# A change to a kernel

A Trainium2 kernel in raw Bass. Each change is traced through the code before it is run; then its result is given, and at the end why.

## The inputs

From the reference program:

~~~python
D_MODEL = 2048
BATCH = 1
SEQ = 256
DEPTH = 1
CTX_LEN = 256
GRID_W = 64
EPS = 1e-6
F32 = jnp.float32
S5_WIDTH = D_MODEL // 2
S5_GROUP = 16
S5_GROUPS = S5_WIDTH // S5_GROUP
S5_STATE = 64
SCAN_CHUNK = 128
LRU_WIDTH = D_MODEL // 2
LRU_HEADS = 16
LRU_BLOCK = LRU_WIDTH // LRU_HEADS
LRU_C = 8.0
CONV_W = 4
CONV_PAD_LO = (CONV_W - 1) // 2
CONV_PAD_HI = CONV_W - 1 - CONV_PAD_LO
N_KEYS = 128
N_EXPERTS = N_KEYS * N_KEYS
PEER_HEADS = 8
PEER_TOPK = 16
PEER_DKEY = 256
PEER_HALF = PEER_DKEY // 2
TOKEN_BLOCK = 128
IN_WIDTH = S5_WIDTH + 2 * LRU_WIDTH + 2 * D_MODEL
kernel_name = 'hybrid_s5_rglru_peer_dit'
~~~

The reference program's inputs, by name, type and shape:

~~~text
x: float32 [1, 256, 2048]
c: float32 [1, 2048]
ctx: float32 [1, 256, 2048]
c_ctx: float32 [2048]
w_ada: float32 [1, 2048, 12288]
b_ada: float32 [1, 12288]
g_norm1: float32 [1, 2048]
w_in: float32 [1, 2048, 7168]
s5_a_re: float32 [1, 2, 64, 64]
s5_a_im: float32 [1, 2, 64, 64]
s5_log_dt: float32 [1, 2, 64]
s5_b_re: float32 [1, 2, 64, 64, 16]
s5_b_im: float32 [1, 2, 64, 64, 16]
s5_c_re: float32 [1, 2, 64, 16, 64]
s5_c_im: float32 [1, 2, 64, 16, 64]
s5_d: float32 [1, 1024]
s5_w_glu: float32 [1, 1024, 1024]
lru_conv_w: float32 [1, 4, 1024]
lru_conv_b: float32 [1, 1024]
lru_lambda: float32 [1, 2, 1024]
lru_w_r: float32 [1, 2, 16, 64, 64]
lru_b_r: float32 [1, 2, 1024]
lru_w_i: float32 [1, 2, 16, 64, 64]
lru_b_i: float32 [1, 2, 1024]
w_proj_a: float32 [1, 1024, 2048]
w_proj_b: float32 [1, 1024, 2048]
w_out: float32 [1, 2048, 2048]
g_norm2: float32 [1, 2048]
peer_w_query: float32 [1, 2048, 2048]
peer_sub_keys: float32 [1, 2, 128, 128]
peer_u: float32 [1, 16384, 2048]
peer_v: float32 [1, 16384, 2048]
g_final: float32 [2048]
~~~

## The kernel

This version passes the check below. Parts that the changes do not touch are left out, as marked.

~~~python
from contextlib import ExitStack
import numpy as np
import concourse.bass as bass
from concourse import mybir
F32 = mybir.dt.float32
U32 = mybir.dt.uint32
ALU = mybir.AluOpType
ACT = mybir.ActivationFunctionType
AX = mybir.AxisListType
P = 128
D = 2048
T = 256
KD = D // P
W = D // 2
KW = W // P
GRID_W = 64
ROWS = T // GRID_W
EPS = 1e-6
LRU_C = 8.0
CONV = 4
G, H, N, Q = 64, 16, 64, 8
NC = 2 * T // Q
NL = T // Q
GS = 4
NSTAGE = G // GS
NLAG = 2 * Q - 1
COLS = 256
FIRST_CHUNKS = (1, 0)
LATE_CHUNKS = (2, 3, 4, 5)
NB = 6
NG8 = KD // 2
# ... lines 32 to 40 left out
TWO_PI_1 = 6.28125
TWO_PI_2 = float(np.float32(round((2 * np.pi - TWO_PI_1) * 2 ** 21) / 2 ** 21))
TWO_PI_3 = float(2 * np.pi - TWO_PI_1 - TWO_PI_2)
PI = float(np.nextafter(np.float32(np.pi), np.float32(0)))
MAGIC = 1.5 * 2 ** 23
LOWEST = -3.0e38
def build(nc, t):
    ctx = ExitStack()
    with ctx:
        def sb(name, shape, dt=F32, stack=ctx):
            return stack.enter_context(nc.sbuf_tensor(name, shape, dt))[(slice(None),) * len(shape)]
        def sem(name):
            return ctx.enter_context(nc.semaphore(name))
        gates_dram = nc.dram_tensor("gates_dram", (2 * KD, P, T), F32, kind="Internal").ap()
        mods_dram = nc.dram_tensor("mods_dram", (2, 6 * D), F32, kind="Internal").ap()
        u_dram = nc.dram_tensor("u_dram", (KW, P, Q, NC), F32, kind="Internal").ap()
        y_dram = nc.dram_tensor("y_dram", (Q, H, G, NL), F32, kind="Internal").ap()
        w_ring = sb("w_ring", [P, RING, UK, COLS])
        ident = sb("ident", [P, P])
        mT = sb("mT", [P, KD, T])
        nT = sb("nT", [P, KD, 2 * T])
# ... lines 62 to 70 left out
        unit_done, ada_used, last_used = sem("unit_done"), sem("ada_used"), sem("late_used")
# ... lines 72 to 165 left out
        def load_unit(eng, u):
            src, slot, freed, _ = units[u]
            if freed is not None:
                eng.wait_ge(freed[0], freed[1])
            dst = w_ring[:, slot]
            if len(src.shape) == 2:
                dst = row_view(dst)
# ... lines 173 to 184 left out
def stepper(eng, s):
    count = {}
    def link(ins, signal=None):
        x = s if signal is None else signal
        count[id(x)] = count.get(id(x), 0) + 1
        ins.then_inc(x, 1)
        eng.wait_ge(x, count[id(x)])
    return link
def last_unit(v, unit, u, total, scol, k, used):
# ... lines 194 to 196 left out
    else:
        ins = v.scalar_tensor_tensor(total, w, scol[:, k, 0:1], total, ALU.mult, ALU.add)
    ins.then_inc(used[0], 1)
    v.wait_ge(used[0], used[1])
def mixer(nc, t, ctx, sem, w_ring, ident, mT, nT, scol, notfirst, units, load_unit, unit, places, acc_full, acc_free,
          unit_done, ada_used, late_sems, fin_full, fin_used, mods_dram, u_dram, y_dram, gates_dram):
    ada_at, last_at, pair_at, glu_at, fin_at, fin_count = places
    last_used, last_sum, mod_free, mods_out, vec_in = late_sems
    with ExitStack() as st:
        def sb(name, shape, dt=F32):
            return st.enter_context(nc.sbuf_tensor(name, shape, dt))[(slice(None),) * len(shape)]
        ps = st.enter_context(nc.psum_tensor("ps", [P, 8, 512], F32))[:, :, :]
# ... lines 209 to 211 left out
        pcol = sb("pcol", [P, 88])
        bcol = sb("bcol", [P, 48])
        mcol = sb("mcol", [P, 2, KD, 2])
        sel = sb("sel", [P, 2])
# ... lines 216 to 228 stand in the diff
        sm = sb("sm", [P, 20, G])
        pP = sb("pP", [P, 2, G, Q])
        pwq = sb("pwq", [P, 2, G, Q])
        kzero = sb("kzero", [H, G, H])
        Cc = sb("Cc", [P, 2, G, H])
        Bb = sb("Bb", [P, 2, G, H])
        eb = sb("eb", [P, 2, G, 8])
        ea = sb("ea", [P, 2, G, 8])
        dT = sb("dT", [H, G])
        big = sb("big", [P, 14656])
        xt = [big[:, i * D:(i + 1) * D] for i in range(4)]
        cnat = big[:, 4 * D:4 * D + 2 * KW * P].rearrange("p (r g n) -> p r g n", r=2, g=KW)
        anat = big[0:G, 4 * D + 2048:4 * D + 2048 + 256].rearrange("p (r n) -> p r n", r=2)
        dnat = big[0:G, 4 * D + 2304:4 * D + 2320]
        btmp = big[:, 4 * D + 2320:4 * D + 2320 + 2 * G * H].rearrange("p (r g h) -> p r g h", r=2, g=G)
        pw = big[:, 12560:12560 + 2 * 9 * G].rearrange("p (r g j) -> p r g j", r=2, g=G)
        o = [0]
        def take(n):
            o[0] += n
            return big[:, o[0] - n:o[0]]
        vraw = take(2 * 512).rearrange("p (b n) -> p b n", b=2)
        xc = take(4 * 512).rearrange("p (b n) -> p b n", b=4)
        rt = take(6 * 512).rearrange("p (b d n) -> p b d n", b=3, d=2)
        ig = take(6 * 512).rearrange("p (b d n) -> p b d n", b=3, d=2)
# ... lines 253 to 255 left out
        M = take(3 * 2 * GS * Q * H).rearrange("p (b r g n h) -> p b r g n h", b=3, r=2, g=GS, n=Q)
        Mt = take(GS * Q * H).rearrange("p (g n h) -> p g n h", g=GS, n=Q)
# ... lines 258 to 264 stand in the diff
        Ssb = take(2 * GS * NC).rearrange("p (r g c) -> p r g c", r=2, g=GS)
        Sr = take(2 * GS * NC).rearrange("p (r g c) -> p r g c", r=2, g=GS)
        St = take(2 * GS * NC).rearrange("p (r g c) -> p r g c", r=2, g=GS)
        Rt = take(2 * 2 * GS * NC).rearrange("p (b r g c) -> p b r g c", b=2, r=2, g=GS)
        Hs = take(2 * 2 * GS * NL).rearrange("p (b r g c) -> p b r g c", b=2, r=2, g=GS)
# ... lines 270 to 279 stand in the diff
              [mflat[:, i * D:i * D + 2 * NBC] for i in range(2)] +
              [big[:, i * 2 * NBC:(i + 1) * 2 * NBC] for i in range(5)] + [big[:, 4 * D:4 * D + 2 * NBC]]]
        w_in = t["w_in"].rearrange("a (k p) n -> a p k n", p=P)[0]
        o[0] = 0
        z5 = mT[:, KW:KD, :].rearrange("p k (s c) -> p k s c", s=Q)
        sg = take(2 * T).rearrange("p (b n) -> p b n", b=2)
        ya = take(KW * T).rearrange("p (k n) -> p k n", k=KW)
# ... lines 287 to 299 stand in the diff
        bb_ready, kz_full, kz_done = sem("bb_ready"), sem("kz_full"), sem("kz_done")
        gst_out, sgate_in = [sem("gst_out0"), sem("gst_out1")], [sem("sgate_in0"), sem("sgate_in1")]
        gt_done = sem("gt_done")
        labs, lexp, sp_done = sem("labs"), sem("lexp"), sem("sp_done")
# ... lines 304 to 310 stand in the diff
        u_out, u_in = sem("u_out"), sem("u_in")
        m_done, pb_done, k_full, x_full, pt_done = (sem("m_done"), sem("pb_done"), sem("k_full"),
# ... lines 313 to 318 left out
        s5_setup, ssb_read = sem("s5_setup"), sem("ssb_read")
        k_copied, mi_done, rot_done = sem("k_copied"), sem("mi_done"), sem("rot_done")
# ... lines 321 to 333 left out
                bank_of += [(fin_bank[p, x][0], 3 * p + x + 1) for x in range(2)]
        NFIRST, NLATE = len(FIRST_CHUNKS), len(LATE_CHUNKS)
# ... lines 336 to 342 stand in the diff
            for i in range(Q):
                sp.dma_start(Tz[i * H:(i + 1) * H, s % 2], kv[0:H, :, (Q - 1 - i) * H:(2 * Q - 1 - i) * H])\
                  .then_inc(t_in[s % 2], 16)
        @block.sync
        def _(sp):
            crow_v = crow[:, :]
            sp.dma_start(crow_v[0:KD], t["c"].rearrange("a (k p) -> (a k) p", p=P)).then_inc(crow_in, 16)
            sp.dma_start(crow_v[KD:2 * KD], t["c_ctx"].rearrange("(k p) -> k p", p=P)).then_inc(crow_in, 16)
            for i in range(2, 4):
                sp.dma_start(xt[i], t["x"][0, (i - 2) * P:(i - 1) * P, :]).then_inc(x_in[i], 16)
            sp.dma_start(mrow[0:32], t["b_ada"][0, 0:2 * D].rearrange("(k p) -> k p", p=P)).then_inc(mrow_in, 16)
            sp.dma_start(mrow[32:48], t["g_norm1"].rearrange("a (k p) -> (a k) p", p=P)).then_inc(mrow_in, 16)
            sp.dma_start(prow[0:32], t["lru_conv_w"].rearrange("a w (k p) -> (a w k) p", p=P)).then_inc(rows_in, 16)
            sp.dma_start(prow[32:40], t["lru_conv_b"].rearrange("a (k p) -> (a k) p", p=P)).then_inc(rows_in, 16)
            sp.dma_start(prow[40:56], t["lru_lambda"].rearrange("a d (k p) -> (a d k) p", p=P)).then_inc(rows_in, 16)
            sp.dma_start(prow[56:72], t["lru_b_r"].rearrange("a d (k p) -> (a d k) p", p=P)).then_inc(rows_in, 16)
            sp.dma_start(prow[72:88], t["lru_b_i"].rearrange("a d (k p) -> (a d k) p", p=P)).then_inc(rows_in, 16)
            for u in range(RING):
                load_unit(sp, u)
            for u in range(RING, NUNITS_HERE + RING):
                s, x = divmod(u - STAGE_UNITS, 3)
                if x == 0 and 2 <= s < NSTAGE + 2:
                    toeplitz(sp, s - 2)
                load_unit(sp, u)
# ... lines 367 to 374 stand in the diff
                pool.dma_start(anat[:, r, :].rearrange("g (d n) -> g d n", d=2),
                               t[name].rearrange("a d g n -> g (a d) n")).then_inc(s5_in, 16)
            for d in range(2):
# ... lines 378 to 397 stand in the diff
                    .then_inc(mods_out, 16)
            pool.wait_ge(acc_free, V0 + NB)
            link(pool.memset(mod_rows[:], 0.0))
            load_bias(0)
            for r, name in enumerate(("s5_b_re", "s5_b_im")):
                for d in range(2):
                    pool.dma_start(Bb[d * N:(d + 1) * N, r], t[name][0, d].rearrange("g n h -> n g h"))\
                        .then_inc(b_in, 16)
            def store_mods(q):
                pool.wait_ge(mod_free, NG8 + q + 1)
                at = LATE_CHUNKS[q] * D
                pool.dma_start(mods_dram[0, at:at + D].rearrange("(j n) -> j n", j=4), mod_rows[0:P:32])\
                    .then_inc(mods_out, 16)
            for k in range(KW):
                pool.wait_ge(acc_free, U0 + k + 1)
                pool.dma_start(u_dram[k], zu[:, k % 2]).then_inc(u_out, 16)
                pool.wait_ge(u_out, 16 * (k + 1))
            for s in range(Q):
                for g in range(GS):
                    src = u_dram[:, :, s, :].rearrange("k (a b h) c -> b h (k a) c", h=H, b=GS)[g]
# ... lines 418 to 421 left out
            def build_pb(s):
                g = slice(s * GS, (s + 1) * GS)
                pr, pi = (pP[:, r, g, :].unsqueeze(3).to_broadcast([P, GS, Q, H]) for r in range(2))
# ... lines 425 to 441 left out
            def rotations(s):
# ... lines 443 to 455 left out
                for r in range(2):
                    ins = pool.tensor_tensor(Rt[:, s % 2, r], notfirst[:].unsqueeze(1).to_broadcast([P, GS, NC]),
                                             sm[:, 11, g].unsqueeze(2).to_broadcast([P, GS, NC]), ALU.mult)
                    if r == 0:
                        link(ins)
# ... lines 461 to 467 stand in the diff
                pool.wait_ge(acc_free, S0 + 2 * s + 2)
# ... lines 469 to 496 left out
            for c in range(D // COLS):
# ... lines 498 to 503 left out
                if 4 <= c < 7:
                    r, src = vectors[c - 4]
                    pool.dma_start(vec[:, r], src.to_broadcast([P, D])).then_inc(vec_in[r], 16)
# ... lines 507 to 509 left out
        def _(act):
            link = stepper(act, act_s)
            for i in range(2):
                act.dma_start(xt[i], t["ctx"][0, i * P:(i + 1) * P, :]).then_inc(x_in[i], 16)
            def load_w6(g):
# ... lines 515 to 576 stand in the diff
                for d in range(2):
                    act.wait_ge(et_done, 4 * k + d + 1)
                    act.activation(rt[:, b, d, :], rt[:, b, d, :], ACT.Tanh, scale=sp8[:, 8 * d + k:8 * d + k + 1])\
                        .then_inc(et_done, 1)
            def roots(k):
                act.wait_ge(q_ready, k + 1)
                for d in range(2):
                    act.activation(rt[:, k % 3, d, :], rt[:, k % 3, d, :], ACT.Sqrt).then_inc(sq_done, 1)
            for i in range(2 * KW):
                act.wait_ge(acc_full, V0 + i + 1)
                src = ps[:, acc_bank(V0 + i), :]
                if i < KW:
                    if 2 <= i < NB:
                        act.wait_ge(conv_done, i - 1)
                    dst = vraw[:, i % 2] if i < NB else raw2[:, i % 2]
# ... lines 592 to 611 left out
            def evac_kst(s):
# ... lines 613 to 621 stand in the diff
                act.activation(kst[0:H, :, Q - 1, :], kzero[:, s * GS:(s + 1) * GS, :], ACT.Copy).then_inc(k_copied, 1)
            def evac_s(s):
# ... lines 624 to 628 left out
                act.activation(o_[0:N], v[0:N], ACT.Copy).then_inc(ssb_done, 1)
                for h_ in range(2):
                    c = slice(h_ * NL, (h_ + 1) * NL)
                    act.activation(o_[N:P, :, c], v[N:P, :, c][:, :, ::-1], ACT.Copy).then_inc(ssb_done, 1)
            def evac_yt(s):
# ... lines 634 to 636 left out
                act.activation(yT, ps[:, 7, 0:P], ACT.Copy).then_inc(yt_done, 1)
# ... lines 638 to 678 left out
            act.wait_ge(h_done, NSTAGE * 4)
            for k in range(KW):
# ... lines 681 to 683 left out
                act.activation(sg[:, k % 2], ps[:, k % 2, 0:T], ACT.Sigmoid).then_inc(acc_free, 1)
        @block.vector
        def _(v):
            link = stepper(v, dve)
# ... lines 688 to 690 left out
            def step(ins):
                link_base[0] += 1
                ins.then_inc(dve, 1)
# ... lines 694 to 708 stand in the diff
            v.wait_ge(tr_setup, 3)
# ... lines 710 to 737 stand in the diff
                step(tt(o_re, ar, br, ALU.mult))
# ... lines 739 to 821 left out
            EM, R1, CM, CS, XR, XI, CR, CI, DEN = 10, 11, 12, 13, 14, 15, 16, 17, 18
            setup = parameters()
            for g in range(NG8):
                v.wait_ge(sel_done, g + 1)
                ks = slice(2 * g, 2 * g + 2)
                for c in range(2):
                    bias = bcol[:, 16 * (1 - c) + 2 * g:16 * (1 - c) + 2 * g + 2].unsqueeze(2).to_broadcast([P, 2, 2])
                    step(tt(mcol[:, c, ks, :], ps[:, 1, 4 * c:4 * c + 4].rearrange("p (k r) -> p k r", r=2), bias,
                            ALU.add))
                stt(mcol[:, 0, ks, :], mcol[:, 0, ks, :], 1.0,
                    bcol[:, 32 + 2 * g:34 + 2 * g].unsqueeze(2).to_broadcast([P, 2, 2]), ALU.add, ALU.mult)\
# ... lines 833 to 841 stand in the diff
                pass
            def conv(k):
                v.wait_ge(acc_free, V0 + k + 1)
                if k >= 4:
                    v.wait_ge(g_full, 4 * (k - 3))
                src, dst = (vraw if k < NB else raw2)[:, k % 2], xc[:, k % 4]
# ... lines 848 to 867 left out
            def scans(k):
# ... lines 869 to 878 left out
                tt(yl[:, k], rt[:, b, 0, T:2 * T], rt[:, b, 1, T:2 * T], ALU.add).then_inc(lru_done, 1)
# ... lines 880 to 882 left out
            for k in range(KW):
                q_of(k)
# ... lines 885 to 901 stand in the diff
                    v.wait_ge(ada_used, KD * (NFIRST + 1))
                else:
# ... lines 904 to 914 stand in the diff
                c_r, c_i = (Cc[:, r, g, :].unsqueeze(2).to_broadcast([P, GS, Q, H]) for r in range(2))
# ... lines 916 to 922 left out
                tt(M[:, b, 1], M[:, b, 1], Mt, ALU.subtract).then_inc(m_done, 1)
                v.wait_ge(m_done, s + 1)
            def state_scan(s):
# ... lines 926 to 945 left out
                for lo, hi, d in ((0, N, 1), (N, P, -1)):
                    h_ = Hs[lo:hi, s % 2]
                    tt(h_[:, 0, :, ::d], gc[lo:hi, 0], gs[lo:hi, 1], ALU.subtract).then_inc(h_done, 1)
                    tt(h_[:, 1, :, ::d], gc[lo:hi, 1], gs[lo:hi, 0], ALU.add).then_inc(h_done, 1)
                v.wait_ge(h_done, 4 * s + 4)
            for k in range(KW):
# ... lines 952 to 954 left out
                   gk.rearrange("p (r w) -> p r w", w=GRID_W), ALU.mult).then_inc(gt_done, 1)
# ... lines 956 to 961 stand in the diff
                w = row_view(unit(v, last_at[k]))
                for n, (total, lo, hi) in enumerate(sums):
# ... lines 964 to 967 left out
                    if n < len(sums) - 1:
                        step(ins)
# ... lines 970 to 975 stand in the diff
                    state_scan(s - 1)
                if s + 1 < NSTAGE:
# ... lines 978 to 982 left out
            v.wait_ge(y_full, NSTAGE)
# ... lines 984 to 1013 left out
        def _(pe):
# ... lines 1015 to 1036 left out
            def group_unit(g, x):
                if x == 0 and g >= 1:
                    pe.wait_ge(mod_free, g)
                w = unit(pe, ada_at[4 * g + x])
                ada_n[0] += 1
                c, half = divmod(x, 2)
                for k in range(UK):
                    j = k % 4
                    last = pe.matmul(ps[32 * j:32 * j + 32, 0, c * COLS:(c + 1) * COLS], scol[:, half * UK + k, :],
                                     w[:, k, :], start=(half == 0 and k < 4), stop=(half == 1 and k >= 4))
                last.then_inc(ada_used, 1)
            def group_columns(g):
# ... lines 1049 to 1054 stand in the diff
                    last = pe.matmul(ps[:, 1, 2 * x:2 * x + 2], part[:, g % 2, x * P:(x + 1) * P], sel[:],
                                     start=True, stop=True)
                last.then_inc(sel_done, 1)
            def front_product(g, m):
                kb, b = divmod(m, NB)
                k = 2 * g + kb
# ... lines 1061 to 1068 stand in the diff
                    last.then_inc(acc_full, 1)
                elif m == 2 * NB - 1:
                    last.then_inc(w6_used, 1)
            def columns(a, lo, hi, spots=((), ())):
                w = [unit(pe, u) for u in pair_at[a // 2]]
                for j in range(2):
# ... lines 1075 to 1082 left out
                        for _ in range(spots[j].count(k)):
                            late_unit()
# ... lines 1085 to 1163 stand in the diff
                                last.then_inc(k_full, 1)
                pe.wait_ge(pb_done, s + 1)
# ... lines 1166 to 1172 left out
            def s5_states(s):
                pe.wait_ge(pt_done, s + 1)
                pe.wait_ge(u_in, 16 * Q * GS)
# ... lines 1176 to 1199 left out
            def s5_out_rows(s):
                pe.wait_ge(yt_done, s + 1)
                pe.transpose(ps[:, 7, P:2 * P], yT, ident[:]).then_inc(y_tr, 1)
            def fin(c, x):
                bank, used = fin_bank[c, x]
# ... lines 1205 to 1211 stand in the diff
                    pe.wait_ge(mod_free, NG8 + 2)
                else:
                    pe.wait_ge(ysb_done, NSTAGE)
# ... lines 1215 to 1230 left out
            def last_rows(q):
# ... lines 1232 to 1236 left out
                for j in range(4):
                    at = slice(j * 512, (j + 1) * 512)
# ... lines 1239 to 1285 left out
        def sb(name, shape, dt=F32):
            return st.enter_context(nc.sbuf_tensor(name, shape, dt))[(slice(None),) * len(shape)]
        ps = st.enter_context(nc.psum_tensor("ps2", [P, 8, 512], F32))[:, :, :]
# ... lines 1289 to 1481 left out
            def step(ins):
                n[0] += 1
                ins.then_inc(dve3, 1)
                v.wait_ge(dve3, n[0])
# ... lines 1486 to 1756 left out
~~~

## The check

Each version is built for the chip and then run in the instruction-level simulator with its race detector on. The run must end, and the outputs must be finite and agree with the reference within bounds. A version can fail by a data race, a semaphore race, a deadlock, NaN or inf, wrong values, a read of memory that it has not written, or a refusal by the build. The simulator fills memory that was never written with NaN and refuses most reads of bytes that still belong to an earlier tile. The race detector takes semaphore waits and drains, with what follows from them, as order. Queue order serves between TensorE's matmuls and transposes, except in the row-tile case below; on another engine it does not order a compute instruction's write after an earlier compute instruction's read, whatever the distance. It also counts as data races, when nothing orders them, two engines on one PSUM bank and 32-partition quadrant, reads included; two matmuls from different row tiles of one tiling mode into one bank and quadrant; and two Pool instructions in which different Q7 cores both read or both write the same 16 partitions, the cores being counted from each operand's start partition. A wait on an engine's compute instruction covers its earlier compute instructions. Most reads of SBUF or PSUM bytes last written under another tensor's name are refused, padding included.

## Change 1, to the kernel above

~~~diff
--- before.py
+++ after.py
@@ -216,13 +216,11 @@
         xss = sb("xss", [P, 8])
         lsm = sb("lsm", [P, 8, 16])
         sp8 = sb("sp8", [P, 16])
-        bd = mT[:, 0:KW, :].rearrange("p t (x c) -> p t x c", x=2)
-        bd2 = mT[:, KW:KD, :].rearrange("p t (x c) -> p t x c", x=2)
+        bd = mT[:, KW:KD, :].rearrange("p k (d x c) -> p k d x c", d=2, x=2)
         yl = mT[:, 0:KW, :]
         zu = sb("zu", [P, 2, Q, NC])
-        last_c = sb("last_c", [P, 256])
+        last_c = sb("last_c", [P, 320])
         U = nT[:, :, 0:T].rearrange("p k (g c) -> p k g c", g=GS)
-        sqt = nT.rearrange("p k n -> p (k n)")[:, 0:D]
         part = zu.rearrange("p b s c -> p b (s c)")
         gst = sb("gst", [P, 2, 2, T])
         raw2 = gst.rearrange("p b x n -> p b (x n)")
@@ -258,7 +256,7 @@
         PB = take(2 * GS * P).rearrange("p (r g s h) -> p r g s h", r=2, g=GS, s=Q)
         PBt = take(GS * P).rearrange("p (g s h) -> p g s h", g=GS, s=Q)
         PT = take(2 * 2 * GS * P).rearrange("p (b r g n) -> p b r g n", b=2, r=2, g=GS)
-        kst = take(GS * NLAG * H).rearrange("p (g n h) -> p g n h", g=GS, n=NLAG)
+        kst = take(GS * 2 * Q * H).rearrange("p (g n h) -> p g n h", g=GS, n=2 * Q)
         Tz = take(2 * GS * P).rearrange("p (b g n) -> p b g n", b=2, g=GS)
         rot = take(2 * 2 * GS * NC).rearrange("p (b x g c) -> p b x g c", b=2, x=2, g=GS)
         rtmp = take(GS * NC).rearrange("p (g c) -> p g c", g=GS)
@@ -270,10 +268,14 @@
         ysb = take(2 * GS * NL).rearrange("p (b g c) -> p b g c", b=2, g=GS)
         yT = take(P)
         assert o[0] <= 14656, o
-        sums = [(zu.rearrange("p b s c -> p (b s c)"), 0, 1024), (big[:, 13888:14656], 1024, 1792),
-                (last_c[:, :], 1792, 2048)]
+        sums = [(zu.rearrange("p b s c -> p (b s c)"), 0, 1024), (big[:, 13952:14656], 1024, 1728),
+                (last_c[:, :], 1728, 2048)]
         fin_sum = big[:, 8192:8192 + D]
-        diagx = Bb.rearrange("p r g h -> p (r g h)")[:, 0:4 * P].rearrange("p (i n) -> p i n", i=4)
+        bflat = Bb.rearrange("p r g h -> p (r g h)")
+        diagx = bflat[:, 0:4 * P].rearrange("p (i n) -> p i n", i=4)
+        rstd_row = bflat[:, 4 * P:8 * P]
+        ones = bflat[:, 8 * P:9 * P]
+        sqt = Cc.rearrange("p r g h -> p (r g h)")
         mflat = mT.rearrange("p k n -> p (k n)")
         NBC = NB * P
         w6 = [x.rearrange("p (k n) -> p k n", k=2) for x in
@@ -287,13 +289,14 @@
         yb = take(KW * T).rearrange("p (k n) -> p k n", k=KW)
         sgate = take(2 * 2 * 512).rearrange("p (b x n) -> p b x n", b=2, x=2)
         mt2 = take(2 * 512).rearrange("p (x n) -> p x n", x=2)
-        id0, id_ready = sem("id0"), sem("id_ready")
+        id_ready = sem("id_ready")
         x_in = [sem(f"x_in{i}") for i in range(4)]
         crow_in, rows_in, s5_in, b_in = sem("crow_in"), sem("rows_in"), sem("s5_in"), sem("b_in")
-        bd_zero, bd_in = sem("bd_zero"), sem("bd_in")
+        bd_in = sem("bd_in")
         silu_sig, silu_done, tr_setup, cols_done = sem("silu_sig"), sem("silu_done"), sem("tr_setup"), sem("cols_done")
         tr_s5 = sem("tr_s5")
         ss_done, ms_done, rstd_done, diagx_done = sem("ss_done"), sem("ms_done"), sem("rstd_done"), sem("diagx_done")
+        rstd_full, rstd_ready, ones_ready = sem("rstd_full"), sem("rstd_ready"), sem("ones_ready")
         dt_done, re_done, tanh_done, th_done, sin_done = (sem("dt_done"), sem("re_done"), sem("tanh_done"),
                                                            sem("th_done"), sem("sin_done"))
         sel_done, nt_raw = sem("sel_done"), sem("nt_raw")
@@ -304,7 +307,7 @@
         w6_in = [sem(f"w6_in{i}") for i in range(4)]
         w6_used, sel_ready, setup_read = sem("w6_used"), sem("sel_ready"), sem("setup_read")
         mrow_in, norm_ready, scol_zero = sem("mrow_in"), sem("norm_ready"), sem("scol_zero")
-        nt_tr, nt_ctx, nt_lat = sem("nt_tr"), sem("nt_ctx"), sem("nt_lat")
+        nt_tr, nt_scaled, nt_done = sem("nt_tr"), sem("nt_scaled"), sem("nt_done")
         conv_done, g_full, g_sig, et_done, q_ready, sq_done, lru_done = (
             sem("conv_done"), sem("g_full"), sem("g_sig"), sem("et_done"), sem("q_ready"), sem("sq_done"),
             sem("lru_done"))
@@ -336,7 +339,7 @@
         def acc_bank(a):
             return 2 + a if a < NB else a % 2
         def toeplitz(sp, s):
-            sp.wait_ge(k_copied, 3 * s + 3)
+            sp.wait_ge(k_copied, 5 * s + 5)
             if s >= 2:
                 sp.wait_ge(y_full, s - 1)
             kv = kst.rearrange("p g n h -> p g (n h)")
@@ -367,8 +370,7 @@
         @block.gpsimd
         def _(pool):
             link = stepper(pool, pool_s)
-            pool.memset(ident[:], 0.0).then_inc(id0, 1)
-            pool.wait_ge(id0, 1)
+            link(pool.memset(ident[:], 0.0))
             pool.affine_select(out=ident[:], in_=ident[:], compare_op=ALU.not_equal, fill=1.0, base=0,
                                pattern=[[-1, P]], channel_multiplier=1).then_inc(id_ready, 1)
             for r, name in enumerate(("s5_a_re", "s5_a_im")):
@@ -378,20 +380,18 @@
                 src = t["s5_log_dt"][0, d:d + 1, :].to_broadcast([N, G])
                 pool.dma_start(sm[d * N:(d + 1) * N, 0, :], src).then_inc(s5_in, 16)
             pool.dma_start(dnat, t["s5_d"].rearrange("a (g h) -> (a g) h", h=H)).then_inc(s5_in, 16)
+            pool.wait_ge(ada_used, 9)
             for r, name in enumerate(("s5_c_re", "s5_c_im")):
                 for d in range(2):
                     pool.dma_start(cnat[:, r, :, d * N:(d + 1) * N],
                                    t[name][0, d].rearrange("(k g) h n -> (g h) k n", g=8)).then_inc(s5_in, 16)
             pool.wait_ge(w6_used, 2)
-            pool.memset(mT[:], 0.0).then_inc(bd_zero, 1)
-            pool.wait_ge(bd_zero, 1)
             pool.wait_ge(ada_used, NFIRST * KD - 2)
-            for d, dst in enumerate((bd, bd2)):
+            for d in range(2):
                 for x, name in enumerate(("lru_w_r", "lru_w_i")):
                     src = t[name][0, d].rearrange("(k e) i j -> e i k j", e=2)
                     for e in range(2):
-                        pool.dma_start(dst[e * 64:(e + 1) * 64, :, x, e * 64:(e + 1) * 64], src[e])\
-                            .then_inc(bd_in, 16)
+                        pool.dma_start(bd[e * 64:(e + 1) * 64, :, d, (x + e) % 2, :], src[e]).then_inc(bd_in, 16)
             def load_bias(q):
                 at = LATE_CHUNKS[q] * D
                 pool.dma_start(mod_rows[0:P:32], t["b_ada"][0, at:at + D].rearrange("(j n) -> j n", j=4))\
@@ -461,7 +461,7 @@
                     else:
                         ins.then_inc(rot_done, 1)
                         pool.wait_ge(rot_done, s + 1)
-            pool.wait_ge(s5_setup, 4)
+            pool.wait_ge(s5_setup, 8)
             pool.wait_ge(bb_ready, 2)
             pool.wait_ge(lru_done, KW)
             def store_gates(s):
@@ -515,62 +515,69 @@
                 if g >= 4:
                     act.wait_ge(w6_in[g % 4], 16)
                 act.dma_start(w6[g], w_in[:, 2 * g:2 * g + 2, W:W + NBC]).then_inc(w6_in[g % 4], 16)
-            load_w6(0)
-            load_w6(1)
             act.wait_ge(crow_in, 32)
             act.activation(crow_sig, crow[:, :], ACT.Sigmoid).then_inc(silu_sig, 1)
-            for i in (2, 0, 3, 1):
+            for i in range(4):
                 act.wait_ge(x_in[i], 16)
                 act.activation(sqt, xt[i], ACT.Square, accum_out=xss[:, i:i + 1]).then_inc(ss_done, 1)
-                act.wait_ge(ss_done, (2, 0, 3, 1).index(i) + 1)
+                act.wait_ge(ss_done, i + 1)
             act.wait_ge(ms_done, 1)
             act.activation(xss[:, 4:8], xss[:, 4:8], ACT.Sqrt).then_inc(rstd_done, 1)
             act.wait_ge(rstd_done, 1)
             act.wait_ge(id_ready, 1)
             for i in range(4):
                 act.activation(diagx[:, i], ident[:], ACT.Copy, scale=xss[:, 4 + i:5 + i]).then_inc(diagx_done, 1)
-            act.wait_ge(s5_in, 16 * 9)
-            act.activation(sm[:, 1, :], sm[:, 0, :], ACT.Exp).then_inc(dt_done, 1)
-            act.wait_ge(labs, 1)
-            act.activation(lsm[:, 1], lsm[:, 0], ACT.Exp, scale=-1.0).then_inc(lexp, 1)
-            for k in range(KD):
-                act.wait_ge(nt_tr, k + 1)
-                act.activation(nT[:, k, :], ps[:, 2 + k % 4, :], ACT.Copy).then_inc(nt_raw, 1)
+            act.wait_ge(nt_raw, KD)
+            load_w6(0)
+            def output_weights(n):
+                r, j = divmod(n, 4)
+                act.wait_ge(tr_s5, n + 2)
+                act.activation(Cc[:, r, j * 16:(j + 1) * 16, :].rearrange("p g h -> p (g h)"), ps[:, 1, 256:512],
+                               ACT.Copy, scale=-1.0 if r else 1.0).then_inc(s5_setup, 1)
             def group_rows(g):
                 act.wait_ge(ada_used, 4 * (g + 1))
                 if g >= 2:
                     act.wait_ge(sel_done, g - 1)
                 act.activation(part[:, g % 2], ps[:, 0, :], ACT.Copy).then_inc(mod_free, 1)
-            act.wait_ge(nt_raw, KD)
             group_rows(0)
-            act.wait_ge(re_done, 1)
-            act.activation(sm[:, 6, :], sm[:, 4, :], ACT.Tanh, scale=0.5).then_inc(tanh_done, 1)
-            act.wait_ge(th_done, 1)
-            act.activation(sm[:, 8, :], sm[:, 7, :], ACT.Sin).then_inc(sin_done, 1)
-            act.activation(sm[:, 9, :], sm[:, 7, :], ACT.Sin, scale=0.5).then_inc(sin_done, 1)
-            load_w6(2)
-            load_w6(3)
+            load_w6(1)
             for g in range(NG8):
-                act.wait_ge(norm_ready, g + 1)
-                for k in (2 * g, 2 * g + 1):
-                    act.activation(nT[:, k, 0:T], nT[:, k, 0:T], ACT.Identity, scale=mcol[:, 0, k, 1:2],
-                                   bias=mcol[:, 1, k, 1:2]).then_inc(nt_ctx, 1)
-                if g + 4 == NG8 - 1:
-                    act.wait_ge(s5_setup, 4)
-                if g + 4 < NG8:
-                    load_w6(g + 4)
+                for n in range(4):
+                    k, x = 2 * g + n // 2, n % 2
+                    act.wait_ge(nt_scaled, 4 * g + n + 1)
+                    act.activation(nT[:, k, x * T:(x + 1) * T], nT[:, k, x * T:(x + 1) * T], ACT.Identity,
+                                   bias=mcol[:, 1, k, 1 - x:2 - x]).then_inc(nt_done, 1)
+                if g == 0:
+                    act.activation(sm[:, 1, :], sm[:, 0, :], ACT.Exp).then_inc(dt_done, 1)
+                    act.wait_ge(labs, 1)
+                    act.activation(lsm[:, 1], lsm[:, 0], ACT.Exp, scale=-1.0).then_inc(lexp, 1)
+                    act.wait_ge(re_done, 1)
+                    act.activation(sm[:, 6, :], sm[:, 4, :], ACT.Tanh, scale=0.5).then_inc(tanh_done, 1)
+                    act.wait_ge(th_done, 1)
+                    act.activation(sm[:, 8, :], sm[:, 7, :], ACT.Sin).then_inc(sin_done, 1)
+                    act.activation(sm[:, 9, :], sm[:, 7, :], ACT.Sin, scale=0.5).then_inc(sin_done, 1)
+                if g in (3, 4):
+                    for n in range(4 * g - 12, 4 * g - 9):
+                        output_weights(n)
                 if g + 1 < NG8:
                     group_rows(g + 1)
+                if g in (3, 4):
+                    output_weights(4 * g - 9)
+                if g + 2 < NG8:
+                    load_w6(g + 2)
             def gates(k):
                 b = k % 3
                 if k >= 3:
                     act.wait_ge(lru_done, k - 2)
-                for n in range(4):
-                    d, x = n // 2, n % 2
-                    act.wait_ge(g_full, 4 * k + n + 1)
-                    act.activation((rt, ig)[x][:, b, d, :], ps[:, 2 + n, :], ACT.Sigmoid,
-                                   bias=pcol[:, 56 + 16 * x + 8 * d + k:57 + 16 * x + 8 * d + k]).then_inc(g_sig, 1)
-                act.wait_ge(g_sig, 4 * k + 4)
+                for d in range(2):
+                    act.wait_ge(g_full, 2 * (2 * k + d + 1))
+                    for x, dst in enumerate((rt, ig)):
+                        for e in range(2):
+                            to, at = slice(e * 64, (e + 1) * 64), (x + e) % 2
+                            act.activation(dst[to, b, d, :], ps[at * 64:(at + 1) * 64, 2 + 2 * d + e, :], ACT.Sigmoid,
+                                           bias=pcol[to, 56 + 16 * x + 8 * d + k:57 + 16 * x + 8 * d + k])\
+                                .then_inc(g_sig, 1)
+                act.wait_ge(g_sig, 8 * k + 8)
                 for d in range(2):
                     act.activation(ag[:, b, d, :], rt[:, b, d, :], ACT.Exp, scale=lsm[:, 7, 8 * d + k:8 * d + k + 1])\
                         .then_inc(et_done, 1)
@@ -613,9 +620,9 @@
                 act.wait_ge(k_full, 2 * s + 2)
                 if s >= 1:
                     act.wait_ge(t_in[(s - 1) % 2], 16 * Q * ((s - 1) // 2 + 1))
-                for x in range(2):
-                    act.activation(kst[0:H, :, Q * x:Q * x + Q - 1, :],
-                                   ps[0:H, 2 + x, 0:GS * (Q - 1) * H].rearrange("p (g n h) -> p g n h", g=GS, h=H),
+                lags = kst.rearrange("p g (x n) h -> p g x (n h)", x=2)
+                for g in range(GS):
+                    act.activation(lags[0:H, g, :, 0:(Q - 1) * H], ps[32 * g:32 * g + H, 2:4, 0:(Q - 1) * H],
                                    ACT.Copy).then_inc(k_copied, 1)
                 if s == 0:
                     act.wait_ge(kz_done, 2)
@@ -694,15 +701,22 @@
                 v.wait_ge(dve, link_base[0])
             tt, tsc, stt = v.tensor_tensor, v.tensor_scalar, v.scalar_tensor_tensor
             step(v.memset(notfirst[:, 0:1], 0.0))
+            v.memset(ones, 1.0).then_inc(ones_ready, 1)
             v.memset(scol[:], 0.0).then_inc(scol_zero, 1)
             v.wait_ge(scol_zero, 1)
             v.wait_ge(silu_sig, 1)
             tt(crow[:], crow[:], crow_sig, ALU.mult).then_inc(silu_done, 1)
             v.wait_ge(tr_setup, 1)
             v.tensor_copy(scol[:, :, 0:2], ps[:, 2, 0:32].rearrange("p (j k) -> p k j", j=2)).then_inc(cols_done, 1)
-            v.wait_ge(ss_done, 4)
-            step(tsc(xss[:, 4:8], xss[:, 0:4], 1.0 / D, EPS, ALU.mult, ALU.add))
-            v.reciprocal(xss[:, 4:8], xss[:, 4:8]).then_inc(ms_done, 1)
+            for n in range(KD):
+                x, kk = divmod(n, KD // 2)
+                v.wait_ge(nt_tr, n + 1)
+                v.tensor_copy(nT[:, 2 * kk:2 * kk + 2, x * T:(x + 1) * T],
+                              ps[:, 4 + n % 4, :].rearrange("p (e c) -> p e c", e=2)).then_inc(nt_raw, 1)
+                if n == KD - 3:
+                    v.wait_ge(ss_done, 4)
+                    step(tsc(xss[:, 4:8], xss[:, 0:4], 1.0 / D, EPS, ALU.mult, ALU.add))
+                    v.reciprocal(xss[:, 4:8], xss[:, 4:8]).then_inc(ms_done, 1)
             v.wait_ge(id_ready, 1)
             v.tensor_reduce(sel[:], ident.rearrange("p (j c) -> p c j", j=4)[:, 0:2, :], AX.X, ALU.add)\
                 .then_inc(sel_ready, 1)
@@ -710,28 +724,28 @@
             step(v.tensor_copy(bcol[:], ps[:, 2, 128:176]))
             v.tensor_copy(pcol[:], ps[:, 2, 32:120]).then_inc(setup_read, 1)
             v.wait_ge(setup_read, 1)
+            v.wait_ge(rstd_full, 1)
+            v.tensor_copy(rstd_row, ps[:, 1, :]).then_inc(rstd_ready, 1)
             DT, AR, AI, RE, IM, TH, RED, SN, SH = 1, 2, 3, 4, 5, 6, 7, 8, 9
             s_ = lambda i: sm[:, i, :]
             v.wait_ge(tr_s5, 1)
             step(v.tensor_copy(sm[:, AR:AI + 1, :].rearrange("p x g -> p (x g)"), ps[:, 3, 0:2 * G]))
             step(v.tensor_copy(dT[:], ps[0:H, 3, 2 * G:3 * G]))
-            v.wait_ge(tr_s5, 2)
-            for b in range(4):
-                tsc(Cc[:, b // 2, (b % 2) * 32:(b % 2) * 32 + 32, :].rearrange("p g h -> p (g h)"),
-                    ps[:, 4 + b, :], -1.0 if b >= 2 else 1.0, None, ALU.mult).then_inc(s5_setup, 1)
-            v.wait_ge(s5_setup, 4)
-            lam = pcol[:, 40:56]
-            step(tsc(lsm[:, 2], lam, -1.0, None, ALU.mult))
-            tt(lsm[:, 0], lam, lsm[:, 2], ALU.max).then_inc(labs, 1)
-            v.wait_ge(dt_done, 1)
-            step(tt(s_(IM), s_(AI), s_(DT), ALU.mult))
-            tt(s_(RE), s_(AR), s_(DT), ALU.mult).then_inc(re_done, 1)
-            step(tsc(s_(10), s_(IM), 1.0 / (2 * np.pi), MAGIC, ALU.mult, ALU.add))
-            step(tsc(s_(10), s_(10), MAGIC, None, ALU.subtract))
-            step(stt(s_(RED), s_(10), -TWO_PI_1, s_(IM), ALU.mult, ALU.add))
-            step(stt(s_(RED), s_(10), -TWO_PI_2, s_(RED), ALU.mult, ALU.add))
-            step(stt(s_(RED), s_(10), -TWO_PI_3, s_(RED), ALU.mult, ALU.add))
-            tsc(s_(RED), s_(RED), PI, -PI, ALU.min, ALU.max).then_inc(th_done, 1)
+            v.wait_ge(nt_raw, KD)
+            v.wait_ge(rstd_ready, 1)
+            def angles():
+                lam = pcol[:, 40:56]
+                step(tsc(lsm[:, 2], lam, -1.0, None, ALU.mult))
+                tt(lsm[:, 0], lam, lsm[:, 2], ALU.max).then_inc(labs, 1)
+                v.wait_ge(dt_done, 1)
+                step(tt(s_(IM), s_(AI), s_(DT), ALU.mult))
+                tt(s_(RE), s_(AR), s_(DT), ALU.mult).then_inc(re_done, 1)
+                step(tsc(s_(10), s_(IM), 1.0 / (2 * np.pi), MAGIC, ALU.mult, ALU.add))
+                step(tsc(s_(10), s_(10), MAGIC, None, ALU.subtract))
+                step(stt(s_(RED), s_(10), -TWO_PI_1, s_(IM), ALU.mult, ALU.add))
+                step(stt(s_(RED), s_(10), -TWO_PI_2, s_(RED), ALU.mult, ALU.add))
+                step(stt(s_(RED), s_(10), -TWO_PI_3, s_(RED), ALU.mult, ALU.add))
+                tsc(s_(RED), s_(RED), PI, -PI, ALU.min, ALU.max).then_inc(th_done, 1)
             def cmul(o_re, o_im, ar, ai, br, bi, t1, t2):
                 step(tt(t1, ai, bi, ALU.mult))
                 step(tt(t2, ar, bi, ALU.mult))
@@ -833,9 +847,12 @@
                     .then_inc(norm_ready, 1)
                 v.wait_ge(norm_ready, g + 1)
                 for k in (2 * g, 2 * g + 1):
-                    v.wait_ge(nt_raw, k + 1)
-                    tsc(nT[:, k, T:2 * T], nT[:, k, T:2 * T], mcol[:, 0, k, 0:1], mcol[:, 1, k, 0:1],
-                        ALU.mult, ALU.add).then_inc(nt_lat, 1)
+                    for x in range(2):
+                        nk = nT[:, k, x * T:(x + 1) * T]
+                        stt(nk, nk, mcol[:, 0, k, 1 - x:2 - x], rstd_row[:, x * T:(x + 1) * T], ALU.mult, ALU.mult)\
+                            .then_inc(nt_scaled, 1)
+                if g == 0:
+                    angles()
                 next(setup, None)
                 next(setup, None)
             for _ in setup:
@@ -885,17 +902,26 @@
                 scans(k)
                 if k + 4 < KW:
                     conv(k + 4)
-            v.wait_ge(b_in, 16 * 4)
-            cr, ci = (s_(x).unsqueeze(2).to_broadcast([P, G, H]) for x in (CR, CI))
-            step(tt(btmp[:, 0], ci, Bb[:, 1], ALU.mult))
-            step(tt(btmp[:, 1], ci, Bb[:, 0], ALU.mult))
-            step(tt(Bb[:, 0], cr, Bb[:, 0], ALU.mult))
-            step(tt(Bb[:, 1], cr, Bb[:, 1], ALU.mult))
-            tt(Bb[:, 0], Bb[:, 0], btmp[:, 0], ALU.subtract).then_inc(bb_ready, 1)
-            tt(Bb[:, 1], Bb[:, 1], btmp[:, 1], ALU.add).then_inc(bb_ready, 1)
-            step(tt(kzero[:], ident[0:H, 0:H].unsqueeze(1).to_broadcast([H, G, H]),
-                    dT[:].unsqueeze(2).to_broadcast([H, G, H]), ALU.mult))
-            v.wait_ge(bb_ready, 2)
+            def input_weights(half):
+                cr, ci = (s_(x).unsqueeze(2).to_broadcast([P, G, H]) for x in (CR, CI))
+                if half == 0:
+                    v.wait_ge(b_in, 16 * 4)
+                    step(tt(btmp[:, 0], ci, Bb[:, 1], ALU.mult))
+                    step(tt(btmp[:, 1], ci, Bb[:, 0], ALU.mult))
+                    step(tt(Bb[:, 0], cr, Bb[:, 0], ALU.mult))
+                else:
+                    step(tt(Bb[:, 1], cr, Bb[:, 1], ALU.mult))
+                    tt(Bb[:, 0], Bb[:, 0], btmp[:, 0], ALU.subtract).then_inc(bb_ready, 1)
+                    tt(Bb[:, 1], Bb[:, 1], btmp[:, 1], ALU.add).then_inc(bb_ready, 1)
+                    v.wait_ge(bb_ready, 2)
+            def lag_zero():
+                step(tt(kzero[:], ident[0:H, 0:H].unsqueeze(1).to_broadcast([H, G, H]),
+                        dT[:].unsqueeze(2).to_broadcast([H, G, H]), ALU.mult))
+                for b in range(2):
+                    v.wait_ge(kz_full, b + 1)
+                    kz = kzero[:, b * 32:(b + 1) * 32, :].rearrange("p g h -> p (g h)")
+                    tt(kz, kz, ps[0:H, 4 + b, :], ALU.add).then_inc(kz_done, 1)
+                v.wait_ge(kz_done, 2)
             def late_rows(q):
                 v.wait_ge(mods_out, 32 * q + 16)
                 if q == 0:
@@ -904,11 +930,6 @@
                     v.wait_ge(last_sum, q)
                 tt(mod_rows[:], ps[:, (6, 6, 0)[q], :], mod_rows[:], ALU.add).then_inc(mod_free, 1)
             late_rows(0)
-            for b in range(2):
-                v.wait_ge(kz_full, b + 1)
-                kz = kzero[:, b * 32:(b + 1) * 32, :].rearrange("p g h -> p (g h)")
-                tt(kz, kz, ps[0:H, 4 + b, :], ALU.add).then_inc(kz_done, 1)
-            v.wait_ge(kz_done, 2)
             def build_m(s):
                 b, g = s % 3, slice(s * GS, (s + 1) * GS)
                 pr, pi = (pwq[:, r, g, :].unsqueeze(3).to_broadcast([P, GS, Q, H]) for r in range(2))
@@ -956,6 +977,8 @@
                 v.wait_ge(gt_done, k + 1)
                 v.tensor_copy(yl[:, k], gk).then_inc(yb_done, 1)
                 v.wait_ge(yb_done, k + 1)
+                if k in (2, 3):
+                    input_weights(k - 2)
             def last_vector(k):
                 if k == 0:
                     v.wait_ge(u_out, 16 * KW)
@@ -970,6 +993,7 @@
                     else:
                         ins.then_inc(last_used, 1)
                         v.wait_ge(last_used, k + 1)
+            lag_zero()
             build_m(0)
             for s in range(NSTAGE + 1):
                 if s >= 1:
@@ -1049,6 +1073,7 @@
                 pe.wait_ge(mod_free, g + 1)
                 if g == 0:
                     pe.wait_ge(sel_ready, 1)
+                    pe.wait_ge(rstd_ready, 1)
                 else:
                     pe.wait_ge(norm_ready, g)
                 for x in range(4):
@@ -1061,8 +1086,7 @@
                 if m == 0:
                     pe.wait_ge(w6_in[g % 4], 16 * (g // 4 + 1))
                 if b == 0:
-                    pe.wait_ge(nt_ctx, k + 1)
-                    pe.wait_ge(nt_lat, k + 1)
+                    pe.wait_ge(nt_done, 2 * (k + 1))
                 last = pe.matmul(ps[:, acc_bank(b), :], w6[g][:, kb, b * P:(b + 1) * P], nT[:, k, :],
                                  start=(k == 0), stop=(k == KD - 1))
                 if k == KD - 1:
@@ -1085,79 +1109,99 @@
                     yield
             def lag_zero():
                 pe.wait_ge(bb_ready, 2)
-                pe.wait_ge(s5_setup, 4)
+                pe.wait_ge(s5_setup, 8)
+                pe.wait_ge(g_sig, 8 * KW)
                 for g in range(G):
                     for r in range(2):
                         last = pe.matmul(ps[0:H, 4 + g // 32, (g % 32) * H:(g % 32 + 1) * H], Bb[:, r, g, :],
                                          Cc[:, r, g, :], start=(r == 0), stop=(r == 1))
                     if g % 32 == 31:
                         last.then_inc(kz_full, 1)
+            for x in range(2):
+                for i in range(2):
+                    pe.wait_ge(x_in[2 * x + i], 16)
+                for kk in range(KD // 2):
+                    n = x * KD // 2 + kk
+                    if n >= 4:
+                        pe.wait_ge(nt_raw, n - 3)
+                    for j in range(4):
+                        k = 2 * kk + j // 2
+                        last = pe.transpose(ps[:, 4 + n % 4, j * P:(j + 1) * P], xt[2 * x + j % 2][:, k * P:(k + 1) * P],
+                                            ident[:])
+                    last.then_inc(nt_tr, 1)
             pe.wait_ge(mrow_in, 16 * 2)
             pe.transpose(ps[:, 2, 128:176], mrow[:], ident[0:48, 0:48]).then_inc(tr_setup, 1)
             pe.wait_ge(rows_in, 16 * 5)
             pe.transpose(ps[:, 2, 32:120], prow[:], ident[0:88, 0:88]).then_inc(tr_setup, 1)
-            pe.wait_ge(s5_in, 16 * 9)
+            pe.wait_ge(ones_ready, 1)
+            pe.wait_ge(diagx_done, 4)
+            for i in range(4):
+                last = pe.matmul(ps[:, 1, i * P:(i + 1) * P], ones, diagx[:, i], start=True, stop=True)
+            last.then_inc(rstd_full, 1)
+            pe.wait_ge(s5_in, 16 * 5)
             for r in range(2):
                 pe.transpose(ps[:, 3, r * G:(r + 1) * G], anat[:, r], ident[0:G, 0:G])
             pe.transpose(ps[0:H, 3, 2 * G:3 * G], dnat, ident[0:G, 0:G]).then_inc(tr_s5, 1)
-            for r in range(2):
-                for k in range(KW):
-                    last = pe.transpose(ps[:, 4 + 2 * r + k // 4, (k % 4) * P:(k % 4 + 1) * P], cnat[:, r, k], ident[:])
-            last.then_inc(tr_s5, 1)
-            pe.wait_ge(diagx_done, 4)
-            pe.wait_ge(setup_read, 1)
-            pe.wait_ge(s5_setup, 4)
-            for k in range(KD):
-                if k >= 4:
-                    pe.wait_ge(nt_raw, k - 3)
-                for i in range(4):
-                    last = pe.matmul(ps[:, 2 + k % 4, i * P:(i + 1) * P], xt[i][:, k * P:(k + 1) * P], diagx[:, i],
-                                     start=True, stop=True)
-                last.then_inc(nt_tr, 1)
-                if k in (7, 8, 11, 12):
-                    group_unit(0, (7, 8, 11, 12).index(k))
+            pe.wait_ge(nt_raw, KD)
+            def output_weights(n):
+                if n == 0:
+                    pe.wait_ge(s5_in, 16 * 9)
+                else:
+                    pe.wait_ge(s5_setup, n)
+                r, j = divmod(n, 4)
+                for k in range(2):
+                    last = pe.transpose(ps[:, 1, (2 + k) * P:(3 + k) * P], cnat[:, r, 2 * j + k], ident[:])
+                last.then_inc(tr_s5, 1)
+            for x in range(4):
+                group_unit(0, x)
             group_columns(0)
-            pe.wait_ge(nt_raw, KD)
             for g in range(NG8):
                 for m in range(2 * NB):
                     front_product(g, m)
+                    if g in (3, 4) and m in (0, 2, 4, 6):
+                        output_weights(4 * g - 12 + m // 2)
                     if g + 1 < NG8:
-                        if m in (0, 2, 4, 7):
-                            group_unit(g + 1, (0, 2, 4, 7).index(m))
-                        if m == 10:
+                        if m in (1, 5):
+                            group_unit(g + 1, m // 2)
+                            group_unit(g + 1, m // 2 + 1)
+                        if m == 9:
+                            if g in (3, 4):
+                                pe.wait_ge(s5_setup, 4 * g - 8)
                             group_columns(g + 1)
             def gates(k):
                 pe.wait_ge(conv_done, k + 1)
                 if k >= 1:
-                    pe.wait_ge(g_sig, 4 * k)
+                    pe.wait_ge(g_sig, 8 * k)
                 else:
                     pe.wait_ge(acc_free, 4)
                     pe.wait_ge(bd_in, 16 * 8)
-                for i in range(4):
-                    pe.matmul(ps[:, 2 + i, :], (bd, bd2)[i // 2][:, k, i % 2, :], xc[:, k % 4], start=True, stop=True)\
-                        .then_inc(g_full, 1)
+                for d in range(2):
+                    for e in range(2):
+                        half = slice(e * 64, (e + 1) * 64)
+                        pe.matmul(ps[:, 2 + 2 * d + e, :], bd[half, k, d].rearrange("p x c -> p (x c)"),
+                                  xc[half, k % 4], start=True, stop=True).then_inc(g_full, 1)
             for c in range(NB // 2, KW):
                 spots = ((), ()) if c < KW // 2 else ((7, 7), (7, 7))
                 for j, _ in enumerate(columns(V0 + 2 * c, 0, 2 * T, spots)):
                     i = 2 * c + j
                     if 0 <= i - NB < KW:
                         gates(i - NB)
-            lag_zero()
             for c in range(KW // 2):
                 for _ in columns(G0 + 2 * c, T, 2 * T):
                     pass
+            lag_zero()
             def s5_params(s):
                 b = s % 3
                 pe.wait_ge(m_done, s + 1)
                 if s >= 1:
-                    pe.wait_ge(k_copied, 3 * s)
+                    pe.wait_ge(k_copied, 5 * s)
                 else:
-                    pe.wait_ge(g_sig, 4 * KW)
+                    pe.wait_ge(g_sig, 8 * KW)
                 nk = (Q - 1) * H
-                for g in range(GS):
-                    for r in range(2):
+                for r in range(2):
+                    for g in range(GS):
                         for x, part in ((1, slice(0, N)), (0, slice(N, P))):
-                            last = pe.matmul(ps[0:H, 2 + x, g * nk:(g + 1) * nk], Bb[part, r, s * GS + g, :],
+                            last = pe.matmul(ps[32 * g:32 * g + H, 2 + x, 0:nk], Bb[part, r, s * GS + g, :],
                                              M[part, b, r, g, 1 - x:Q - x, :].rearrange("p n h -> p (n h)"),
                                              start=(r == 0), stop=(r == 1))
                             if r == 1 and g == GS - 1:
@@ -1205,7 +1249,7 @@
                 if used is not None:
                     pe.wait_ge(fin_used, used)
                 elif bank in (2, 3):
-                    pe.wait_ge(k_copied, 3 * NSTAGE)
+                    pe.wait_ge(k_copied, 5 * NSTAGE)
                 elif bank in (4, 5):
                     pe.wait_ge(pt_done, NSTAGE)
                 elif bank == 6:
~~~

### Trace

1. Hunks in order.
- `bd` becomes one view of `mT[:, KW:KD]`; `last_c` goes 256→320; `sqt` leaves `nT`.
- `kst` grows to 16 lag slots, and the `sums` split moves to 13952/1728.
- `Bb` hosts `diagx`, `rstd_row` and `ones`; `Cc` hosts `sqt`.
- Semaphores: `id0`, `bd_zero`, `nt_ctx`, `nt_lat` go; `rstd_full`, `rstd_ready`, `ones_ready`, `nt_scaled`, `nt_done` come.
- `toeplitz` waits 5 per stage. Pool: memset of `mT` gone, `cnat` loads wait `ada_used` 9, new `bd` placement, `s5_setup` 8.
- ACT: squares reordered, w6 loads later, bias only, `output_weights`, split gate evacuation, `evac_kst` per group.
- DVE: evacuates transposes, scales by `rstd_row`; `angles`, `input_weights` and `lag_zero` move.
- PE: transposes through banks 4..7, rstd broadcast in bank 1, `output_weights` in bank 1, 64-row gate matmuls, `lag_zero` after the G columns, lag products at partitions 32g.

2. Layout of `big`. Do the offsets agree with 13952? From M: 3072+512=3584, PB 4608, PBt 5120, PT 7168, kst 8192, Tz 9216, rot 10240, rtmp 10496, Ssb 11008, Sr 11520, St 12032, Rt 13056, Hs 13568, ysb 13824, yT 13952. This requires an offset reset in lines 253–255, and the old 13888 agrees with that reset. 14656−13952=704=1728−1024, and 320=2048−1728. How the left-out `last_rows` lines slice `sums` is not visible. SBUF growth is 256 bytes per partition; the total cannot be formed.

3. Transposes. n=0: bank 4 holds k=0,1 by tiles 0,1; the copy writes `nT[:, 0:2, 0:256]`. n=8: x=1, tiles 2,3, columns 256:512. n=15: bank 7, k=14,15. PE waits `nt_raw` n−3 before reusing a bank. Identity needs `id_ready`. DVE's `wait_ge(tr_setup, 1)` before PE's two printed setup transposes means the crow transpose sits in lines 1015–1036; its wait is unseen. Bank 2: DVE copies `scol` before any `nt_raw`, and PE has waited `nt_raw` 12 before its mrow transpose, so that read is ordered.

4. rstd. ACT squares into `Cc`, waiting `ss_done` after each. DVE at n=13 waits `ss_done` 4, which needs only `x_in` and crow. PE waits `ones_ready` and `diagx_done` 4; ones.T @ diag gives rstd[c] on every partition. DVE waits `rstd_full`, copies, then waits `rstd_ready` before scaling. `Bb` is overwritten only after `acc_free` V0+NB, which follows every `nt_scaled`. The stt's two SBUF tensors both start at partition 0, so no quadrant hazard. Index 1−x gives context index 1 for x=0, as before; ACT then adds the bias.

5. The removed ACT wait on `s5_in` 144: is `sm[:, 0]` landed at the Exp? PE waits `s5_in` 80 (2+2+1 DMAs), `tr_s5` 1 reaches DVE, then `nt_scaled` reaches ACT. Could cnat completions fill that 80? Pool issues them only after `ada_used` 9, and PE's first group unit comes after its wait on 80. Closed by PE program order.

6. w6 memory. w6[2..6] lie in `big` 0..7680, over xt; they load after ACT's `nt_raw` KD wait, and ACT's own squares are waited. w6[7] is 8192:9728 over cnat, loaded at g=5, after ACT's `tr_s5` 9. `anat` and `dnat` lie higher. w6[1] lies in `bd`'s range; Pool waits `w6_used` 2 and `ada_used` 30. Without the memset, is all of `bd` written? For e=0, x=0,1 fill slots 0,1; for e=1, slots 1,0. Full.

7. Bank 1: DVE reads columns 0:8 while PE and ACT use 256:512. The Trainium skill's PSUM page says collisions are judged by bank and quadrant, so disjoint columns do not help. g=3: `front_product(3, 0)` waits `nt_done` 14, which follows DVE's bank 1 read for group 3. Then `output_weights(0)` transposes; each next n waits `s5_setup` n. At m=9 PE waits `s5_setup` 4 before `group_columns(4)`; so DVE's next read follows ACT's fourth. g=4 repeats with 8. Cycle? ACT does n=0,1,2 (PE m=0,2,4), `group_rows(4)` (units at m=1,5, `ada_used` 20), then n=3 (m=6). PE reaches m=6 needing `s5_setup` 3 and `nt_done` 16, both already given. No cycle. cnat arrives: `ada_used` 9 falls in g=1.

8. `angles` at g=0: DVE has issued four `nt_scaled`, ACT goes on to Exp, `labs`, `re_done`, `th_done` in matching order. `setup` first runs after it.

9. Gates. Half e, bank 2+2d+e: slot (x+e)%2 gives partitions at*64 for matrix x. ACT reads those and writes `to`. The two row tiles use different banks; `g_full` 4k+2 and 4k+4 include both tiles' increments. ACT adds 8 `g_sig`, and PE waits 8k. Conv's `4*(k-3)` still fits four `g_full` per k. Is ACT moving 64 partitions to another start, bias on the output side, legal? The Trainium skill does not forbid it; the dim-0 partition rule is met. Whether left-out scan lines wait on `g_sig` is unseen; `et_done` follows ACT's full wait.

10. Lags. PE writes `ps[32g:32g+16, 2+x, 0:112]`; x=1 uses rows 0:64 in bank 3, x=0 rows 64:128 in bank 2, so no row tiles share a bank. Does the start for g=1 erase g=0's sum, r being outer? The PSUM page limits the clear to bank × written quadrants, and each g has its own. `k_full` rises twice, once per row tile. ACT makes 4+1=5 `k_copied`; waits say 5s, 5s+5, 5*NSTAGE. `toeplitz` reads slots 7..14 for i=0 and 0..7 for i=7; slot 15 is never read.

11. Late order. `input_weights` runs at k=2,3 of the DVE gate loop and needs only `b_in`; `btmp` 10512..12560 meets Ssb..Rt, whose Pool writers come after `bb_ready`. PE finishes the G columns before waiting `bb_ready`, so DVE's gate loop can proceed. PE's banks 4,5 wait `g_sig` 64. DVE `lag_zero` precedes `build_m(0)`, and PE's parameters wait `m_done`, so the kz reads are finished. Does DVE see ACT's `Cc` in `build_m`? `kz_full` follows PE's `s5_setup` 8. Products in `input_weights` keep the old order.

12. Pool's identity: `link` counts `pool_s` from 1 and waits before `affine_select`. Nothing breaks.

13. Weighing: no printed line yields a race, cycle or wrong index. Riskiest new access is the shared use of bank 1, closed by `pe.wait_ge(s5_setup, 4 * g - 8)` and `pe.wait_ge(nt_done, 2 * (k + 1))`. Left over are unseen lines around `last_rows`, the scans and `id_ready`. The forecast is a pass.

Verdict before the run: it passes the check (chance of passing: 80 in 100).

### Result

The version passed the check.

## Why change 1 passed

A near version failed with a data race:

~~~text
PsumBankConflict: PSUM bank conflict (core 0): PE WRITE(ps) and the earlier DVE READ(ps) both use PSUM bank 4, partitions 0-31, and nothing orders them: the earlier instruction is DVE instruction #469 and engine PE is only synchronized with DVE instructions through #467.
Prior Instruction I-3108 : DVE TensorTensor wait:S[kz_full]>=1 out=[dt.float32@kzero_set:[[1024, 16], [1, 512]]] in=[dt.float32@kzero_set:[[1024, 16], [1, 512]], dt.float32@ps_set+2048:[[4096, 16], [1, 512]]] op=AluOpType.add  update:S[kz_done]++1
[cut]
~~~

From that version to this one:

~~~diff
--- before.py
+++ after.py
@@ -220,5 +220,5 @@
         yl = mT[:, 0:KW, :]
         zu = sb("zu", [P, 2, Q, NC])
-        last_c = sb("last_c", [P, 256])
+        last_c = sb("last_c", [P, 320])
         U = nT[:, :, 0:T].rearrange("p k (g c) -> p k g c", g=GS)
         part = zu.rearrange("p b s c -> p b (s c)")
@@ -269,6 +269,6 @@
         yT = take(P)
         assert o[0] <= 14656, o
-        sums = [(zu.rearrange("p b s c -> p (b s c)"), 0, 1024), (big[:, 13888:14656], 1024, 1792),
-                (last_c[:, :], 1792, 2048)]
+        sums = [(zu.rearrange("p b s c -> p (b s c)"), 0, 1024), (big[:, 13952:14656], 1024, 1728),
+                (last_c[:, :], 1728, 2048)]
         fin_sum = big[:, 8192:8192 + D]
         bflat = Bb.rearrange("p r g h -> p (r g h)")
@@ -994,6 +994,6 @@
                         ins.then_inc(last_used, 1)
                         v.wait_ge(last_used, k + 1)
+            lag_zero()
             build_m(0)
-            lag_zero()
             for s in range(NSTAGE + 1):
                 if s >= 1:
~~~

The place most easily broken is DVE's read of PSUM banks 4 and 5 in `lag_zero`: `tt(kz, kz, ps[0:H, 4 + b, :], ALU.add).then_inc(kz_done, 1)`. Likely the next PE writer of bank 4 is the stage-0 work after `pe.wait_ge(pb_done, s + 1)`; its body is left out.

The order comes from `lag_zero()` standing just before `build_m(0)`. DVE then waits `kz_done` 2 before it starts the M build, whose last instruction raises `m_done`. PE's `pe.wait_ge(m_done, s + 1)` in `s5_params(0)` therefore covers both kz reads, since a wait on an engine's compute instruction covers its earlier compute instructions.

The near version called `build_m(0)` first and `lag_zero()` second. `m_done` 1 then said nothing about the later kz reads. The message fits: the prior instruction is the DVE add that waits `kz_full` and raises `kz_done`, #469, while PE is synchronized only through #467. The rule, one bank and 32-partition quadrant for two engines with reads included, comes from the message and from the PSUM page. The near version's other differing lines, the `sums` split and `last_c`, do not touch bank 4.

The trace in hindsight. The forecast was right. Step 11 decided it: "DVE `lag_zero` precedes `build_m(0)`, and PE's parameters wait `m_done`, so the kz reads are finished." That is the order whose loss the near version shows. Step 13 ranked bank 1 as the riskiest access instead; the near run points to bank 4, though the bank 1 waits also hold.



Step 2's inferred reset, step 3's crow transpose, the `last_rows` slices and step 9's scan lines rested on left-out code. Step 9 also left the legality of moving 64 partitions to another start to the absence of a rule. The pass settles these doubts for the simulator only; on a chip they are not run.

To carry over. When a DVE read of PSUM is moved among other DVE work, check that what PE waits on before rewriting that bank still covers the read, as when the semaphore is raised by the read itself or by a DVE compute instruction after it.
